# A change to a kernel

A Trainium2 kernel in Tile for eight cores. Each change is traced through the code before it is run; then its result is given, and at the end why.

## The inputs

From the reference program:

~~~python
D_MODEL = 2048
BATCH = 1
SEQ = 512
DEPTH = 2
D_FOURIER = D_MODEL // 4
FOURIER_GROUP = 128
N_FOURIER_GROUPS = D_FOURIER // FOURIER_GROUP
D_DIFF = D_MODEL // 2
DIFF_HEAD_DIM = 128
DIFF_HALF_DIM = DIFF_HEAD_DIM // 2
N_DIFF_HEADS = D_DIFF // DIFF_HEAD_DIM
D_GMLP = D_MODEL - D_FOURIER - D_DIFF
GMLP_GROUP = 128
N_GMLP_GROUPS = D_GMLP // GMLP_GROUP
CHUNK = 128
SPLIT_SIZES = (D_FOURIER, D_FOURIER, D_DIFF, D_DIFF, D_DIFF, D_DIFF, D_GMLP, D_GMLP, D_GMLP)
D_IN = sum(SPLIT_SIZES)
N_BUCKETS = 32
MAX_DISTANCE = 128
Q_BLOCK = 128
EPS = 1e-6
kernel_name = "hybrid_fourier_diffattn_sgu_encoder"
_drawn_inputs = setup_float32
def setup_float32(seed: int = 0) -> dict:
    key = jax.random.key(0)
    ks = jax.random.split(key, 13)
    nrm = jax.random.normal
    x = nrm(ks[0], (BATCH, SEQ, D_MODEL), jnp.float32)
    w_in = nrm(ks[1], (DEPTH, D_MODEL, D_IN), jnp.float32) * D_MODEL ** -0.5
    pre_gain = 1.0 + 0.02 * nrm(ks[2], (DEPTH, D_MODEL), jnp.float32)
    post_gain = 1.0 + 0.02 * nrm(ks[3], (DEPTH, D_MODEL), jnp.float32)
    w_fourier = nrm(ks[4], (DEPTH, D_FOURIER, D_FOURIER), jnp.float32) * D_FOURIER ** -0.5
    lambda_qk = 0.1 * nrm(ks[5], (DEPTH, 4, DIFF_HALF_DIM), jnp.float32)
    diff_out_gain = 1.0 + 0.02 * nrm(ks[6], (DEPTH, D_DIFF), jnp.float32)
    sg_v_gain = 1.0 + 0.02 * nrm(ks[7], (DEPTH, D_GMLP), jnp.float32)
    w_spatial = nrm(ks[8], (DEPTH, N_GMLP_GROUPS, CHUNK, CHUNK), jnp.float32) * CHUNK ** -0.5
    b_spatial = 1.0 + 0.02 * nrm(ks[9], (DEPTH, N_GMLP_GROUPS, CHUNK), jnp.float32)
    w_out = nrm(ks[10], (DEPTH, D_MODEL, D_MODEL), jnp.float32) * D_MODEL ** -0.5
    rel_bias = 0.5 * nrm(ks[11], (N_BUCKETS, N_DIFF_HEADS), jnp.float32)
    return {"x": x, "w_in": w_in, "pre_gain": pre_gain, "post_gain": post_gain,
            "w_fourier": w_fourier, "lambda_qk": lambda_qk, "diff_out_gain": diff_out_gain,
            "sg_v_gain": sg_v_gain, "w_spatial": w_spatial, "b_spatial": b_spatial,
            "w_out": w_out, "rel_bias": rel_bias}
def setup_float32(seed=0):
    import zlib
    import numpy as np
    out = dict(_drawn_inputs(seed))
    spreads = {}
    factors = {}
    for name, (base, spread) in spreads.items():
        noise = np.random.default_rng([zlib.crc32(name.encode()), seed]).standard_normal(out[name].shape)
        drawn = base * np.exp(spread * noise) if base else spread * noise
        out[name] = __import__('jax').numpy.asarray(drawn.astype(out[name].dtype))
    for name, factor in factors.items():
        out[name] = (out[name] * factor).astype(out[name].dtype)
    return out
def setup_inputs():
    return {k: jnp.asarray(v).astype(jnp.bfloat16) for k, v in setup_float32(0).items()}
~~~

## The kernel

This version passes the check below. Lines that stand in the diff are not repeated here, as marked.

~~~python
import math
import numpy as np
import ml_dtypes
import concourse.bass as bass
from concourse import mybir
BF = mybir.dt.bfloat16
F32 = mybir.dt.float32
ACT = mybir.ActivationFunctionType
ALU = mybir.AluOpType
AX = mybir.AxisListType
GROUPS = [list(range(8))]
EPS = 1e-6
def input_shard_spec():
    return {}
def _consts():
    bf = ml_dtypes.bfloat16
    n = np.arange(128)
    ang = 2 * np.pi * ((n[:, None] * n[None, :]) % 128) / 128
    cg, sg = np.cos(ang), np.sin(ang)
    cs = [np.concatenate([cg[:, h * 64:h * 64 + 64], -sg[:, h * 64:h * 64 + 64]], 1) for h in range(2)]
    rel = np.arange(1024) - 511
    a = np.abs(rel)
    large = 8 + np.array([int(np.floor(8 * math.log2(max(v, 1) / 8) / 4 + 1e-9)) if v >= 8 else 0 for v in a])
    bucket = np.where(rel > 0, 16, 0) + np.where(a < 8, a, np.minimum(large, 15))
    onehot = np.zeros((128, 1024))
    onehot[bucket[:1023], np.arange(1023)] = 1.0
    kc = np.concatenate([np.eye(128), cs[0], cs[1]], 1).astype(bf)
    oh = onehot[:32].astype(bf)
    s = np.arange(512)
    sang = 2 * np.pi * ((s[:, None] * s[None, :]) % 512) / 512
    c, sn = np.cos(sang).reshape(4, 128, 512), np.sin(sang).reshape(4, 128, 512)
    dft = np.stack([c, sn]).transpose(2, 0, 1, 3).reshape(128, 4096).astype(bf)
    return kc, oh, dft
def kernel(tc, ins, outs):
    nc = tc.nc
    kc_np, oh_np, dft_np = _consts()
    kc_d = nc.inline_tensor(kc_np, name="kconst")
    oh_d = nc.inline_tensor(oh_np, name="ohconst")
    dft_d = nc.inline_tensor(dft_np, name="dftconst")
    pid = nc.sync.partition_id()
    gpid = nc.gpsimd.partition_id()
    x = ins["x"]
    w_in, w_out = ins["w_in"], ins["w_out"]
    with (
        tc.sbuf_pool(name="const", bufs=1) as cp,
        tc.sbuf_pool(name="work", bufs=2) as wp,
        tc.psum_pool(name="ps", bufs=1) as pp,
        tc.tile_pool(name="dram", bufs=1, space=bass.MemoryType.DRAM) as dp,
# ... lines 49 to 56 stand in the diff
        xt = ct([128, 4, 2048], BF, "xt", tag="big")
        xv = x[0].rearrange("(t p) d -> p t d", p=128)
        W, Wo = [], []
        for l in range(2):
            share = {"vu1": "wq0", "g21": "wtk0", "bg1": "wk0"}
            W.append({n: ct([128, 16, 256 if n == "tk" else 128], BF, f"w{n}{l}", tag=share.get(f"{n}{l}"))
                      for n in ("k", "tk", "q", "vu", "g2", "bg")})
            Wo.append(ct([128, 2, 8, 256], BF, f"wo{l}"))
# ... lines 65 to 74 stand in the diff
            for n in names:
                if n in ("q", "k", "bg"):
                    load_cols(w[n], l, pid * 128 + {"q": 1024, "k": 2048, "bg": 4096}[n], 128)
                elif n == "tk":
                    load_cols(w[n][:, :, 128:192], l, pid * 64, 64)
                    load_cols(w[n][:, :, 0:128], l, pid * 128 + 3072, 128)
                    load_cols(w[n][:, :, 192:256], l, pid * 64 + 5632, 64)
                elif n == "vu":
                    load_cols(w[n][:, :, 0:64], l, oth * 64 + 5632, 64)
                    load_cols(w[n][:, :, 64:128], l, pid * 64 + 5120, 64)
                else:
                    load_cols(w[n][:, :, 0:64], l, pid * 64 + 512, 64)
                    load_cols(w[n][:, :, 64:128], l, pid * 64 + 6144, 64)
        def load_wo(l):
            o = w_out[l]
            col = bass.ds(pid * 256, 256)
# ... lines 91 to 130 stand in the diff
        ones_bf = ct([128, 128], BF, "ones_bf")
        nc.vector.memset(ones_bf[:], 1.0)
        ones_f = ct([128, 128], F32, "ones_f")
        nc.vector.memset(ones_f[:], 1.0)
        epst = ct([128, 1], F32, "epst")
# ... lines 136 to 143 stand in the diff
        pvp = pmm((128, 22), BF)
        nc.tensor.transpose(pvp[:], stg[:], ident[0:22, 0:22])
        pv = ct([128, 22], F32, "pv")
        nc.vector.tensor_copy(pv[:], pvp[:])
        def rsq(out, in_, scale):
            nc.scalar.activation(out, in_, ACT.Ln, scale=scale, bias=epst[0:in_.shape[0], :])
            nc.scalar.activation(out, out, ACT.Exp, scale=-0.5)
        rtok = [ct([128, 4], F32, f"rtok{l}") for l in range(2)]
        rbc = [ct([128, 512], F32, f"rbc{l}") for l in range(2)]
        xT = [ct([128, 16, 256], BF, f"xT{s}") for s in range(2)]
        hg = [ct([128, 8, 2, 256], BF, f"hg{s}", tag=f"xT{s}") for s in range(2)]
# ... lines 155 to 169 stand in the diff
            rp = pmm((128, 256))
            for u in range(2):
                dgx = wp.tile([128, 128], F32, name="dgx")
# ... lines 173 to 183 stand in the diff
            kT[l] = ct([128, 512], BF, f"kT{l}", tag="kT")
            v[l] = ct([128, 4, 128], BF, f"v{l}", tag="v")
            a[l] = ct([128, 4, 64], BF, f"a{l}", tag="a")
            vs[l] = ct([128, 4, 64], BF, f"vs{l}", tag="vs")
            vg[l] = ct([128, 4, 64], BF, f"vg{l}", tag="vg")
            vu[l] = ct([128, 512], BF, f"vu{l}", tag="vu")
            gt[l] = ct([128, 2, 2, 256], BF, f"gt{l}", tag="gt")
            sown[l] = ct([128, 4], F32, f"sown{l}", tag="sown")
            uvg[l] = ct([128, 8, 512], BF, f"uvg{l}", tag="big")
            yg[l] = [[ct([128, 8, 256], BF, f"yg{l}{s}{h}", tag=f"yg{s}{h}") for h in range(2)] for s in range(2)]
        def feat(n, l, s):
            ps = pmm((128, 256))
            for k in range(16):
                nc.tensor.matmul(ps[:], W[l][n][:, k, :], hT(l, k, s), start=(k == 0), stop=(k == 15))
            return ps
        def sl(s):
            return slice(s * 256, (s + 1) * 256)
        def p_k(l, s):
            ps = feat("k", l, s)
            nc.vector.tensor_tensor(kT[l][:, sl(s)], ps[:], rbc[l][:, sl(s)], op=ALU.mult)
        def p_q(l, s):
            ps = feat("q", l, s)
            nc.vector.scalar_tensor_tensor(qT[l][:, sl(s)], ps[:], 0.125, rbc[l][:, sl(s)], op0=ALU.mult, op1=ALU.mult)
        def p_tok(l, s):
            for t in (2 * s, 2 * s + 1):
                ps = pmm((128, 256))
                o = (t % 2) * 128
                for k in range(16):
                    nc.tensor.matmul(ps[:], hT(l, k, s)[:, o:o + 128], W[l]["tk"][:, k, :], start=(k == 0), stop=(k == 15))
                rt = rtok[l][:, t:t + 1]
                nc.scalar.activation(v[l][:, t, :], ps[:, 0:128], ACT.Copy, scale=rt)
                nc.vector.tensor_scalar(a[l][:, t, :], ps[:, 128:192], rt, None, op0=ALU.mult)
                nc.vector.tensor_scalar(vs[l][:, t, :], ps[:, 192:256], rt, None, op0=ALU.mult)
        def dft_seq(l):
            ps = pmm()
            for h in range(2):
# ... lines 220 to 285 stand in the diff
            for u in range(2):
                ts = slice(u * 128, (u + 1) * 128)
                nc.tensor.matmul(ps[64:128, ts], vg[l][:, 2 * s + u, :], wsT[l][:], start=True, stop=False)
# ... lines 289 to 296 stand in the diff
            nc.tensor.matmul(so[:], ones_bf[:], sqb[:], start=True, stop=True)
            og = wp.tile([128, 256], F32, name="og")
            nc.vector.scalar_tensor_tensor(og[:], o[:], gl[:, l:l + 1], gt[l][:, s, 1, :], op0=ALU.mult, op1=ALU.mult)
            ro = wp.tile([128, 256], F32, name="ro")
# ... lines 301 to 344 stand in the diff
                nc.tensor.matmul(ps[:, u:u + 1], st[:, u * 128:(u + 1) * 128], ones_bf[0:8, 0:1], start=True, stop=True)
            rsq(rtok[1][:, 2 * s:2 * s + 2], ps[:], 1.0 / 2048)
        def resid_tok(s):
            for j in range(2):
                ps = pmm((128, 256))
                for u in range(2):
                    t = 2 * s + u
# ... lines 352 to 391 stand in the diff
        for h in range(2):
            ps = pmm()
            nc.tensor.matmul(ps[:], relbb[:], oh[:, h * 512:(h + 1) * 512], start=True, stop=True)
            nc.vector.tensor_copy(drow[:, h * 512:(h + 1) * 512], ps[:])
        dscr = dp.tile([128, 1024], BF, name="dscr")
        gq.dma_start(out=dscr[:], in_=drow[:])
# ... lines 398 to 403 stand in the diff
        nc.vector.reduce_sum(lsum[:], lprod[:], axis=AX.X)
        lexp = ct([128, 2, 2], F32, "lexp")
        nc.scalar.activation(lexp[:], lsum[:], ACT.Exp)
        neglam = ct([128, 2], F32, "neglam")
        nc.vector.tensor_tensor(neglam[:], lexp[:, :, 1], lexp[:, :, 0], op=ALU.subtract)
        gl = ct([128, 2], F32, "gl")
        for l in range(2):
            li = 0.8 - 0.6 * math.exp(-0.3 * l)
            nc.vector.tensor_scalar(neglam[:, l:l + 1], neglam[:, l:l + 1], -li, None, op0=ALU.add)
            nc.vector.tensor_scalar(gl[:, l:l + 1], pv[:, 20 + l:21 + l], 1.0 - li, None, op0=ALU.mult)
        pgg = ct([128, 2], F32, "pgg")
        nc.vector.tensor_tensor(pgg[:], pv[:, 16:18], pv[:, 18:20], op=ALU.mult)
        wsT, pq = [], []
        for l in range(2):
            ps = pmm((128, 128), BF)
            nc.tensor.transpose(ps[:], ws[:, l, :], ident)
            t_ = ct([128, 128], BF, f"wsT{l}")
            nc.vector.tensor_copy(t_[:], ps[:])
            wsT.append(t_)
            pqt = ct([128, 8, 64], BF, f"pq{l}")
            ps = pmm((128, 8, 64))
            for r in range(8):
                nc.tensor.matmul(ps[:, r, :], kc[:, 128 + 128 * (r % 2):256 + 128 * (r % 2)], wf[:, l, r // 2, :], start=True, stop=True)
# ... lines 427 to 438 stand in the diff
        for j in range(2):
            ps = pmm((128, 512), BF)
            for t in range(4):
# ... lines 442 to 473 stand in the diff
~~~

## The check

Each version is built for the chip and then run in the instruction-level simulator with its race detector on. The run must end, and the outputs must be finite and agree with the reference within bounds. A version can fail by a data race, a semaphore race, a deadlock, NaN or inf, wrong values, a read of memory that it has not written, or a refusal by the build. The simulator fills memory that was never written with NaN and refuses most reads of bytes that still belong to an earlier tile. Tile gives a tile its slot at its first write; tiles of one tag take their slots in the order in which the code first writes them, while other ready work may be reordered; a deadlock over slots is found when the kernel is built.

## Change 1, to the kernel above

~~~diff
--- before.py
+++ after.py
@@ -49,8 +49,8 @@
     ):
         def ct(shape, dt, name, tag=None, bufs=1):
             return cp.tile(shape, dt, name=name, tag=tag or name, bufs=bufs)
-        def pmm(shape=(128, 512), dt=F32):
-            return pp.tile(list(shape), dt, name="pmm", tag="mm", bufs=2)
+        def pmm(shape=(128, 512), dt=F32, tag="mm"):
+            return pp.tile(list(shape), dt, name="p" + tag, tag=tag, bufs={"mm": 3, "lg": 2}[tag])
         kc = ct([128, 384], BF, "kc")
         nc.sync.dma_start(out=kc[:], in_=kc_d[:, :])
         ident = kc[:, 0:128]
@@ -65,10 +65,15 @@
         dft = ct([128, 2, 4, 512], BF, "dft")
         def load_x(t):
             nc.sync.dma_start(out=xt[:, t, :], in_=xv[:, t, :])
+        paced = []
         def load_cols(dst, l, col, n):
             v = w_in[l].rearrange("(t p) c -> p t c", p=128)
             for h in range(2):
-                nc.sync.dma_start(out=dst[:, h * 8:h * 8 + 8, :], in_=v[:, h * 8:h * 8 + 8, bass.ds(col, n)])
+                d = nc.sync.dma_start(out=dst[:, h * 8:h * 8 + 8, :], in_=v[:, h * 8:h * 8 + 8, bass.ds(col, n)])
+                if l == 1:
+                    if len(paced) >= 2:
+                        tc.add_manual_dep(d.ins, paced[-2].ins.name, mybir.DependencyInfo(mybir.DependencyClass.Sync, mybir.DependencyReason.DATA), reason="pace")
+                    paced.append(d)
         oth = pid + 1 - 2 * (pid % 2)
         def load_w(l, names):
             w = W[l]
@@ -91,40 +96,38 @@
             nc.sync.dma_start(out=Wo[l][0:64, 0, :, :], in_=o[0:512, :].rearrange("(r p) c -> p r c", p=64)[:, :, col])
             nc.sync.dma_start(out=Wo[l][64:128, 0, :, :], in_=o[1536:2048, :].rearrange("(r p) c -> p r c", p=64)[:, :, col])
             nc.sync.dma_start(out=Wo[l][:, 1, :, :], in_=o[512:1536, :].rearrange("(r p) c -> p r c", p=128)[:, :, col])
+        stg = ct([22, 128], BF, "stg")
+        nc.sync.dma_start(out=stg[0:16, :], in_=ins["pre_gain"][0].rearrange("(k p) -> k p", p=128))
         load_x(0)
+        nc.sync.dma_start(out=stg[16:18, :], in_=ins["pre_gain"][1].rearrange("(k p) -> k p", p=128)[bass.ds(pid * 2, 2), :])
+        nc.sync.dma_start(out=stg[18:20, :], in_=ins["post_gain"][0].rearrange("(k p) -> k p", p=128)[bass.ds(pid * 2, 2), :])
+        nc.sync.dma_start(out=stg[20:22, :], in_=ins["diff_out_gain"][:, bass.ds(pid * 128, 128)])
         load_x(1)
         load_w(0, ["k"])
         load_x(2)
         load_x(3)
-        load_w(0, ["tk", "q"])
+        load_w(0, ["tk"])
         nc.sync.dma_start(out=dft[:], in_=dft_d[:, :].rearrange("p (a t s) -> p a t s", a=2, t=4))
-        load_w(0, ["vu", "g2", "bg"])
+        load_w(0, ["q", "vu", "g2", "bg"])
         load_wo(0)
-        load_w(1, ["k", "tk", "q", "vu", "g2", "bg"])
-        load_wo(1)
-        stg = ct([22, 128], BF, "stg")
+        relb = ct([32, 1], BF, "relb")
         gq = nc.gpsimd
-        gq.dma_start(out=stg[0:16, :], in_=ins["pre_gain"][0].rearrange("(k p) -> k p", p=128))
-        gq.dma_start(out=stg[16:18, :], in_=ins["pre_gain"][1].rearrange("(k p) -> k p", p=128)[bass.ds(gpid * 2, 2), :])
-        gq.dma_start(out=stg[18:20, :], in_=ins["post_gain"][0].rearrange("(k p) -> k p", p=128)[bass.ds(gpid * 2, 2), :])
-        gq.dma_start(out=stg[20:22, :], in_=ins["diff_out_gain"][:, bass.ds(gpid * 128, 128)])
-        relb = ct([32, 1], BF, "relb")
         gq.dma_start(out=relb[:], in_=ins["rel_bias"][:, bass.ds(gpid, 1)])
         oh = ct([32, 1024], BF, "oh", tag="fin")
         gq.dma_start(out=oh[:], in_=oh_d[:, :])
-        lqk = ct([128, 2, 4, 64], BF, "lqk")
-        gq.dma_start(out=lqk[:], in_=ins["lambda_qk"][:, :, :].partition_broadcast(128))
         wf = ct([128, 2, 4, 64], BF, "wf")
         ws = ct([128, 2, 128], BF, "ws")
         bsr = ct([1, 2, 128], BF, "bsr")
         vgain = ct([128, 2, 64], BF, "vgain")
         pg1 = ct([128, 256], BF, "pg1")
         xown = ct([128, 4, 256], BF, "xown", tag="x1t")
+        lqk = ct([128, 2, 4, 64], BF, "lqk")
         for l in range(2):
             gq.dma_start(out=wf[:, l], in_=ins["w_fourier"][l].rearrange("(g p) c -> p g c", p=128)[:, :, bass.ds(gpid * 64, 64)])
             gq.dma_start(out=ws[:, l, :], in_=ins["w_spatial"][l, bass.ds(gpid // 2, 1), :, :].rearrange("a p q -> p (a q)"))
             gq.dma_start(out=bsr[:, l, :], in_=ins["b_spatial"][l, bass.ds(gpid // 2, 1), :])
             gq.dma_start(out=vgain[:, l, :], in_=ins["sg_v_gain"][l, bass.ds(gpid * 64, 64)].partition_broadcast(128))
+        gq.dma_start(out=lqk[:], in_=ins["lambda_qk"][:, :, :].partition_broadcast(128))
         gq.dma_start(out=pg1[:], in_=ins["post_gain"][1, bass.ds(gpid * 256, 256)].partition_broadcast(128))
         gq.dma_start(out=xown[:], in_=xv[:, :, bass.ds(gpid * 256, 256)])
         nc.scalar.preload_act_table_set("natural_log_exp_and_others")
@@ -136,8 +139,8 @@
         nc.vector.memset(epst[:], EPS)
         warm = ct([128, 512], BF, "warm", tag="rz")
         nc.vector.memset(warm[:], 0.0)
-        wps = pp.tile([128, 512], F32, name="wps", tag="z", bufs=2)
-        for i in range(12):
+        wps = pp.tile([128, 512], F32, name="wps", tag="z", bufs=1)
+        for i in range(8):
             nc.tensor.matmul(wps[:], ones_bf[:], warm[:], start=True, stop=True)
         identf = ct([128, 128], F32, "identf")
         nc.vector.tensor_copy(identf[:], ident)
@@ -155,15 +158,28 @@
         def hT(l, k, s):
             return xT[s][:, k, :] if l == 0 else hg[s][:, k // 2, k % 2, :]
         ss0 = ct([128, 4], F32, "ss0")
+        def sumsq(t):
+            if t % 2 == 0:
+                sq = W[1]["k"]
+                nc.scalar.activation(sq[:].rearrange("p k c -> p (k c)"), xt[:, t, :], ACT.Square, accum_out=ss0[:, t:t + 1])
+            else:
+                sq = W[1]["q"]
+                nc.vector.scalar_tensor_tensor(sq[:].rearrange("p k c -> p (k c)"), xt[:, t, :], 1.0, xt[:, t, :], op0=ALU.mult, op1=ALU.mult, accum_out=ss0[:, t:t + 1])
         def prep_x(s):
-            for t in (2 * s, 2 * s + 1):
-                sq = wp.tile([128, 2048], BF, name="sqx", tag="junk", bufs=1)
-                nc.scalar.activation(sq[:], xt[:, t, :], ACT.Square, accum_out=ss0[:, t:t + 1])
-            for d in range(16):
-                ps = pmm((128, 256), BF)
+            for b in range(4):
+                ps = pmm((128, 4, 256), BF, tag="mm" if b < 2 else "lg")
                 for u in range(2):
-                    nc.tensor.transpose(ps[:, u * 128:(u + 1) * 128], xt[:, 2 * s + u, d * 128:(d + 1) * 128], ident)
-                nc.vector.tensor_scalar(xT[s][:, d, :], ps[:], pv[:, d:d + 1], None, op0=ALU.mult)
+                    for d in range(4):
+                        dd = b * 4 + d
+                        nc.tensor.transpose(ps[:, d, u * 128:(u + 1) * 128], xt[:, 2 * s + u, dd * 128:(dd + 1) * 128], ident)
+                for d in range(4):
+                    dd = b * 4 + d
+                    if d % 2 == 0:
+                        nc.vector.tensor_scalar(xT[s][:, dd, :], ps[:, d, :], pv[:, dd:dd + 1], None, op0=ALU.mult)
+                    else:
+                        nc.scalar.activation(xT[s][:, dd, :], ps[:, d, :], ACT.Copy, scale=pv[:, dd:dd + 1])
+            for u in range(2):
+                sumsq(2 * s + u)
         def prep_r(s):
             ts = slice(2 * s, 2 * s + 2)
             rsq(rtok[0][:, ts], ss0[:, ts], 1.0 / 2048)
@@ -173,11 +189,11 @@
                 nc.vector.tensor_scalar(dgx[:], identf[:], rtok[0][:, 2 * s + u:2 * s + u + 1], None, op0=ALU.mult)
                 nc.tensor.matmul(rp[:, u * 128:(u + 1) * 128], ones_f[:], dgx[:], start=True, stop=True)
             nc.vector.tensor_copy(rbc[0][:, s * 256:(s + 1) * 256], rp[:])
-        def allgather(dst, src, pat="R p f -> S p R f"):
-            with tc.collective(replica_groups=GROUPS, shared_outs=[dst], sems=1) as cc:
-                (recv,) = cc.sems
-                inc = cc.remote_dma_broadcast_einops(dst, src, remote_sem=recv, repeat=pat)
-                cc.wait_inc(recv, inc, acquire=[dst])
+        def coll(stream, outs_):
+            return tc.collective(replica_groups=GROUPS, shared_outs=outs_, sems=len(outs_), stream=stream)
+        def bc(cc, i, dst, src, pat="R p f -> S p R f"):
+            inc = cc.remote_dma_broadcast_einops(dst, src, remote_sem=cc.sems[i], repeat=pat)
+            cc.wait_inc(cc.sems[i], inc, acquire=[dst])
         qT, kT, v, a, vs, vg, vu, gt, uvg, sown, yg = ({} for _ in range(11))
         for l in range(2):
             qT[l] = ct([128, 512], BF, f"qT{l}", tag="qT")
@@ -220,66 +236,78 @@
                 for t in range(4):
                     nc.tensor.matmul(ps[64 * h:64 * h + 64, :], a[l][:, t, :], dft[:, h, t, :], start=(t == 0), stop=(t == 3))
             uv = ct([128, 512], BF, f"uv{l}", tag="uv")
-            nc.vector.tensor_copy(uv[:], ps[:])
-            allgather(uvg[l][:], uv[:])
+            nc.vector.tensor_copy(uv[:, 0:256], ps[:, 0:256])
+            nc.scalar.copy(uv[:, 256:512], ps[:, 256:512])
+            with coll("u", [uvg[l][:]]) as cc:
+                bc(cc, 0, uvg[l][:], uv[:])
+        sqo = {}
         def p_vu(l, s):
             ps = feat("vu", l, s)
             nc.vector.tensor_tensor(vu[l][:, sl(s)], ps[:], rbc[l][:, sl(s)], op=ALU.mult)
-            sqo = wp.tile([64, 256], BF, name="sqo")
-            nc.scalar.activation(sqo[:], vu[l][0:64, sl(s)], ACT.Square)
+            sqo[l, s] = wp.tile([64, 256], BF, name="sqo")
+            nc.scalar.activation(sqo[l, s][:], vu[l][0:64, sl(s)], ACT.Square)
+            for t in (2 * s, 2 * s + 1):
+                jv = wp.tile([128, 64], BF, name="jv")
+                nc.vector.scalar_tensor_tensor(jv[:], vs[l][:, t, :], 1.0, vs[l][:, t, :], op0=ALU.mult, op1=ALU.mult, accum_out=sown[l][:, t:t + 1])
+        def p_vg(l, s):
             so = pmm((128, 2))
             so_ = sown[l][:, 2 * s:2 * s + 2]
             for u in range(2):
-                t = 2 * s + u
-                nc.tensor.matmul(so[:, u:u + 1], sqo[:, u * 128:(u + 1) * 128], ones_bf[0:64, 0:1], start=True, stop=True)
-                jv = wp.tile([128, 64], BF, name="jv")
-                nc.vector.scalar_tensor_tensor(jv[:], vs[l][:, t, :], 1.0, vs[l][:, t, :], op0=ALU.mult, op1=ALU.mult, accum_out=sown[l][:, t:t + 1])
+                nc.tensor.matmul(so[:, u:u + 1], sqo[l, s][:, u * 128:(u + 1) * 128], ones_bf[0:64, 0:1], start=True, stop=True)
             nc.vector.tensor_tensor(so_, so_, so[:], op=ALU.add)
             rsq(so_, so_, 1.0 / 128)
             for t in (2 * s, 2 * s + 1):
                 nc.vector.scalar_tensor_tensor(vg[l][:, t, :], vs[l][:, t, :], sown[l][:, t:t + 1], vgain[:, l, :], op0=ALU.mult, op1=ALU.mult)
-        def p_gates(l, s):
-            g = gt[l][:, s]
-            for h, n in enumerate(("g2", "bg")):
-                ps = feat(n, l, s)
-                nc.vector.tensor_tensor(g[:, h, :], ps[:], rbc[l][:, sl(s)], op=ALU.mult)
-            xc = wp.tile([128, 2, 256], F32, name="xc", tag="f5", bufs=3)
+        def p_gate(l, s, h):
+            g = gt[l][:, s, h, :]
+            ps = feat(("g2", "bg")[h], l, s)
+            nc.vector.tensor_tensor(g, ps[:], rbc[l][:, sl(s)], op=ALU.mult)
+            xc = wp.tile([128, 256], F32, name="xc", tag="f5", bufs=4)
             nc.vector.tensor_scalar(xc[:], g, -40.0, None, op0=ALU.max)
             nc.scalar.activation(xc[:], xc[:], ACT.Exp, scale=-1.0)
             nc.scalar.activation(xc[:], xc[:], ACT.Ln, bias=1.0)
-            sg = wp.tile([128, 2, 256], BF, name="sg")
+            sg = wp.tile([128, 256], BF, name="sg")
             nc.scalar.activation(sg[:], xc[:], ACT.Exp, scale=-1.0)
             nc.vector.tensor_tensor(g, g, sg[:], op=ALU.mult)
-            nc.vector.tensor_tensor(g[64:128, 0, :], g[64:128, 0, :], vu[l][64:128, sl(s)], op=ALU.mult)
-        def attn(l, s):
-            o = pp.tile([128, 256], F32, name="po", tag="o", bufs=1)
-            for u in range(2):
-                i = 2 * s + u
-                qs = slice(i * 128, (i + 1) * 128)
-                nl = wp.tile([128, 2, 512], F32, name="nl")
-                nm = wp.tile([128, 2], F32, name="nm")
-                p = wp.tile([128, 2, 512], BF, name="p")
-                sm = wp.tile([128, 2], F32, name="sm")
+            if h == 0:
+                nc.vector.tensor_tensor(g[64:128, :], g[64:128, :], vu[l][64:128, sl(s)], op=ALU.mult)
+        P = {}
+        def qk(l, i):
+            qs = slice(i * 128, (i + 1) * 128)
+            nl = wp.tile([128, 2, 512], F32, name="nl")
+            nm = wp.tile([128, 2], F32, name="nm")
+            p = wp.tile([128, 2, 512], BF, name="p")
+            sm = wp.tile([128, 2], F32, name="sm")
+            lgs = []
+            for c in range(2):
+                cs = slice(64 * c, 64 * c + 64)
+                lgs.append(pmm(tag="lg"))
+                nc.tensor.matmul(lgs[c][:], qT[l][cs, qs], kT[l][cs, :], start=True, stop=True)
+            for c in range(2):
+                nc.vector.tensor_tensor_reduce(nl[:, c, :], lgs[c][:], tb[:, 384 - 128 * i:896 - 128 * i], -1.0, 3e38, ALU.add, ALU.min, nm[:, c:c + 1])
+                nc.scalar.activation(p[:, c, :], nl[:, c, :], ACT.Exp, bias=nm[:, c:c + 1], scale=-1.0, accum_out=sm[:, c:c + 1])
+            nc.vector.reciprocal(sm[:], sm[:])
+            dg = wp.tile([128, 2, 128], BF, name="dg")
+            nc.vector.tensor_scalar(dg[:, 0, :], ident, sm[:, 0:1], None, op0=ALU.mult)
+            nc.vector.tensor_scalar(dg[:, 1, :], ident, sm[:, 1:2], neglam[:, l:l + 1], op0=ALU.mult, op1=ALU.mult)
+            P[l, i] = [p, dg]
+        def wt(l, i):
+            p, dg = P[l, i]
+            w = pp.tile([128, 4, 128], F32, name="pwt", tag="wt", bufs=1)
+            for kb in range(4):
                 for c in range(2):
-                    cs = slice(64 * c, 64 * c + 64)
-                    lg = pp.tile([128, 512], F32, name="lg", tag="lg", bufs=2)
-                    nc.tensor.matmul(lg[:], qT[l][cs, qs], kT[l][cs, :], start=True, stop=True)
-                    nc.vector.tensor_tensor_reduce(nl[:, c, :], lg[:], tb[:, 384 - 128 * i:896 - 128 * i], -1.0, 3e38, ALU.add, ALU.min, nm[:, c:c + 1])
-                    nc.scalar.activation(p[:, c, :], nl[:, c, :], ACT.Exp, bias=nm[:, c:c + 1], scale=-1.0, accum_out=sm[:, c:c + 1])
-                nc.vector.reciprocal(sm[:], sm[:])
-                dg = wp.tile([128, 2, 128], BF, name="dg")
-                nc.vector.tensor_scalar(dg[:, 0, :], ident, sm[:, 0:1], None, op0=ALU.mult)
-                nc.vector.tensor_scalar(dg[:, 1, :], ident, sm[:, 1:2], neglam[:, l:l + 1], op0=ALU.mult, op1=ALU.mult)
-                wt = pp.tile([128, 4, 128], F32, name="pwt", tag="wt", bufs=1)
-                for kb in range(4):
-                    for c in range(2):
-                        nc.tensor.matmul(wt[:, kb, :], p[:, c, kb * 128:(kb + 1) * 128], dg[:, c, :], start=(c == 0), stop=(c == 1))
-                wts = wp.tile([128, 4, 128], BF, name="wts")
-                nc.scalar.copy(wts[:], wt[:])
-                for kb in range(4):
-                    nc.tensor.matmul(o[:, u * 128:(u + 1) * 128], v[l][:, kb, :], wts[:, kb, :], start=(kb == 0), stop=(kb == 3))
-            return o
-        def y_ac(l, s):
+                    nc.tensor.matmul(w[:, kb, :], p[:, c, kb * 128:(kb + 1) * 128], dg[:, c, :], start=(c == 0), stop=(c == 1))
+            wts = wp.tile([128, 4, 128], BF, name="wts")
+            nc.scalar.copy(wts[:], w[:])
+            P[l, i] = wts
+        O = {}
+        def pv_(l, i):
+            s, u = i // 2, i % 2
+            if u == 0:
+                O[l, s] = pp.tile([128, 256], F32, name="po", tag="o", bufs=1)
+            for kb in range(4):
+                nc.tensor.matmul(O[l, s][:, u * 128:(u + 1) * 128], v[l][:, kb, :], P[l, i][:, kb, :], start=(kb == 0), stop=(kb == 3))
+        def y_ac(l, s, cc):
             ps = pmm((128, 256))
             for r in range(8):
                 nc.tensor.matmul(ps[0:64, :], pq[l][:, r, :], uvg[l][:, r, sl(s)], start=(r == 0), stop=(r == 7))
@@ -289,8 +317,9 @@
                 nc.tensor.matmul(ps[64:128, ts], ones_bf[0:1, 0:64], bsr[:, l, :], start=False, stop=True)
             yac = wp.tile([128, 256], BF, name="yac")
             nc.vector.tensor_tensor(yac[:], ps[:], gt[l][:, s, 0, :], op=ALU.mult)
-            allgather(yg[l][s][0][:], yac[:])
-        def y_b(l, s, o):
+            bc(cc, 0, yg[l][s][0][:], yac[:])
+        def y_b(l, s, cc):
+            o = O[l, s]
             sqb = wp.tile([128, 256], BF, name="sqb")
             nc.scalar.activation(sqb[:], o[:], ACT.Square)
             so = pmm((128, 256))
@@ -301,44 +330,57 @@
             rsq(ro[:], so[:], 1.0 / 128)
             yb = wp.tile([128, 256], BF, name="yb")
             nc.vector.tensor_tensor(yb[:], og[:], ro[:], op=ALU.mult)
-            allgather(yg[l][s][1][:], yb[:])
-        def pz():
-            return pp.tile([128, 512], F32, name="pz", tag="z", bufs=2)
-        def colsum(src, name):
+            bc(cc, 1, yg[l][s][1][:], yb[:])
+        def ycoll(l, s):
+            return coll(s, [yg[l][s][h][:] for h in range(2)])
+        Z = {}
+        def outp(l, s, h):
+            if h == 0:
+                Z[l, s] = pp.tile([128, 2, 256], F32, name="pz", tag="z", bufs=1)
+            z = Z[l, s]
+            for j in range(2):
+                js = slice(j * 128, (j + 1) * 128)
+                for r in range(8):
+                    y = yg[l][s][h][:, r, :]
+                    w = Wo[l][:, h, r, :]
+                    nc.tensor.matmul(z[:, j, :], w[:, js] if l == 0 else y[:, js], y if l == 0 else w,
+                                     start=(h == 0 and j == 0 and r == 0), stop=(h == 1 and r == 7), skip_group_check=True)
+        def colsum_a(src):
+            sq = wp.tile([128, 2, 256], BF, name="sqz")
+            nc.scalar.activation(sq[:], src, ACT.Square)
+            return sq
+        def colsum_b(sq, name, cc, i):
             ps = pmm((1, 256))
             for j in range(2):
-                sq = wp.tile([128, 256], BF, name="sqz")
-                nc.scalar.activation(sq[:], src[j], ACT.Square)
-                nc.tensor.matmul(ps[:], ones_bf[:, 0:1], sq[:], start=(j == 0), stop=(j == 1))
+                nc.tensor.matmul(ps[:], ones_bf[:, 0:1], sq[:, j, :], start=(j == 0), stop=(j == 1))
             s1 = wp.tile([1, 256], BF, name="s1")
             nc.vector.tensor_copy(s1[:], ps[:])
-            st = wp.tile([8, 256], BF, name=name)
-            allgather(st[:], s1[:], pat="R p f -> S (R p) f")
-            return st
+            bc(cc, i, ST[name][:], s1[:], pat="R p f -> S (R p) f")
+        ST = {}
+        def chaincoll(s):
+            for n in ("stz", "stx"):
+                ST[n + str(s)] = wp.tile([8, 256], BF, name=n)
+            return coll(s, [ST[f"stz{s}"][:], hg[s][:].rearrange("p r j f -> p r (j f)"), ST[f"stx{s}"][:]])
         def bcast_rsq(st, out):
             ps = pmm((128, 256))
             nc.tensor.matmul(ps[:], ones_bf[0:8, :], st[:], start=True, stop=True)
             rsq(out, ps[:], 1.0 / 2048)
-        def out0(s):
-            z = [pz() for _ in range(2)]
-            for h in range(2):
-                for j in range(2):
-                    for r in range(8):
-                        nc.tensor.matmul(z[j][:, 0:256], Wo[0][:, h, r, j * 128:(j + 1) * 128], yg[0][s][h][:, r, :],
-                                         start=(h == 0 and r == 0), stop=(h == 1 and r == 7))
-            st = colsum([zz[:, 0:256] for zz in z], "stz")
+        def xg_(s, cc):
+            z = Z[0, s]
             rz = wp.tile([128, 256], F32, name="rz_")
-            bcast_rsq(st, rz[:])
+            bcast_rsq(ST[f"stz{s}"], rz[:])
             xg = wp.tile([128, 2, 256], BF, name="xg")
+            zt = wp.tile([128, 2, 256], F32, name="zt")
             for j in range(2):
-                nc.vector.scalar_tensor_tensor(xg[:, j, :], z[j][:, 0:256], pgg[:, j:j + 1], rz[:], op0=ALU.mult, op1=ALU.mult)
+                nc.vector.scalar_tensor_tensor(xg[:, j, :], z[:, j, :], pgg[:, j:j + 1], rz[:], op0=ALU.mult, op1=ALU.mult)
                 nc.vector.tensor_tensor(xg[:, j, :], xg[:, j, :], xg0[:, j, sl(s)], op=ALU.add)
-            allgather(hg[s][:].rearrange("p r j f -> p r (j f)"), xg[:].rearrange("p j f -> p (j f)"))
+            bc(cc, 1, hg[s][:].rearrange("p r j f -> p r (j f)"), xg[:].rearrange("p j f -> p (j f)"))
             for j in range(2):
-                zt = wp.tile([128, 256], F32, name="zt")
-                nc.vector.scalar_tensor_tensor(zt[:], z[j][:, 0:256], pv[:, 18 + j:19 + j], rz[:], op0=ALU.mult, op1=ALU.mult)
-                nc.vector.tensor_tensor(x1[:, j, sl(s)], x1[:, j, sl(s)], zt[:], op=ALU.add)
-            st = colsum([x1[:, j, sl(s)] for j in range(2)], "stx")
+                nc.vector.scalar_tensor_tensor(zt[:, j, :], z[:, j, :], pv[:, 18 + j:19 + j], rz[:], op0=ALU.mult, op1=ALU.mult)
+                nc.vector.tensor_tensor(x1[:, j, sl(s)], x1[:, j, sl(s)], zt[:, j, :], op=ALU.add)
+            return colsum_a(x1[:, :, sl(s)])
+        def norm1(s):
+            st = ST[f"stx{s}"]
             bcast_rsq(st, rbc[1][:, sl(s)])
             ps = pmm((128, 2))
             for u in range(2):
@@ -352,40 +394,33 @@
                     nc.tensor.transpose(ps[:, u * 128:(u + 1) * 128], x1[:, j, t * 128:(t + 1) * 128], identf[:])
                 nc.vector.tensor_copy(x1t[:, 2 * s:2 * s + 2, j * 128:(j + 1) * 128], ps[:].rearrange("p (t f) -> p t f", t=2))
         ov = outs[0][0].rearrange("(t p) (r f) -> p t r f", p=128, r=8)
-        def out1(s):
-            z = [pz() for _ in range(2)]
-            for h in range(2):
+        def fin_(s):
+            z = Z[1, s]
+            sz = wp.tile([128, 2], F32, name="sz")
+            szg = wp.tile([128, 8, 2], F32, name="szg")
+            fing = ct([128, 8, 512], BF, f"fing{s}", tag=f"xT{s}")
+            with coll(s, [szg[:], fing[:]]) as cc:
                 for u in range(2):
-                    for r in range(8):
-                        nc.tensor.matmul(z[u][:, 0:256], yg[1][s][h][:, r, u * 128:(u + 1) * 128], Wo[1][:, h, r, :],
-                                         start=(h == 0 and r == 0), stop=(h == 1 and r == 7))
-            sz = wp.tile([128, 2], F32, name="sz")
-            for u in range(2):
-                junk = wp.tile([128, 256], BF, name="jz")
-                nc.scalar.activation(junk[:], z[u][:, 0:256], ACT.Square, accum_out=sz[:, u:u + 1])
-            szg = wp.tile([128, 8, 2], F32, name="szg")
-            allgather(szg[:], sz[:])
-            rzt = wp.tile([128, 2], F32, name="rzt")
-            nc.vector.reduce_sum(rzt[:], szg[:].rearrange("p r t -> p t r"), axis=AX.X)
-            rsq(rzt[:], rzt[:], 1.0 / 2048)
-            fin = ct([128, 2, 256], BF, f"fin{s}")
-            for u in range(2):
-                zt = wp.tile([128, 256], F32, name="ztt")
-                nc.vector.scalar_tensor_tensor(zt[:], z[u][:, 0:256], rzt[:, u:u + 1], pg1[:], op0=ALU.mult, op1=ALU.mult)
-                nc.vector.tensor_tensor(fin[:, u, :], x1t[:, 2 * s + u, :], zt[:], op=ALU.add)
-            fing = ct([128, 8, 512], BF, f"fing{s}", tag=f"xT{s}")
-            allgather(fing[:], fin[:].rearrange("p t f -> p (t f)"))
+                    junk = wp.tile([128, 256], BF, name="jz")
+                    nc.scalar.activation(junk[:], z[:, u, :], ACT.Square, accum_out=sz[:, u:u + 1])
+                bc(cc, 0, szg[:], sz[:])
+                rzt = wp.tile([128, 2], F32, name="rzt")
+                nc.vector.reduce_sum(rzt[:], szg[:].rearrange("p r t -> p t r"), axis=AX.X)
+                rsq(rzt[:], rzt[:], 1.0 / 2048)
+                fin = ct([128, 2, 256], BF, f"fin{s}")
+                for u in range(2):
+                    zt = wp.tile([128, 256], F32, name="ztt")
+                    nc.vector.scalar_tensor_tensor(zt[:], z[:, u, :], rzt[:, u:u + 1], pg1[:], op0=ALU.mult, op1=ALU.mult)
+                    nc.vector.tensor_tensor(fin[:, u, :], x1t[:, 2 * s + u, :], zt[:], op=ALU.add)
+                bc(cc, 1, fing[:], fin[:].rearrange("p t f -> p (t f)"))
             fv = fing[:].rearrange("p r (t f) -> p t r f", t=2)
             for u in range(2):
                 nc.sync.dma_start(out=ov[:, 2 * s + u], in_=fv[:, u])
+        pe_order = tc.manual_schedule(engines={mybir.EngineType.PE})
+        pe_order.__enter__()
         prep_x(0)
         prep_r(0)
         p_k(0, 0)
-        prep_x(1)
-        prep_r(1)
-        p_k(0, 1)
-        p_tok(0, 0)
-        p_tok(0, 1)
         relbb = ct([32, 128], BF, "relbb")
         nc.vector.tensor_copy(relbb[:], relb[:].to_broadcast([32, 128]))
         drow = ct([128, 1024], BF, "drow", tag="rz")
@@ -398,6 +433,11 @@
         tb = ct([128, 896], BF, "tb")
         dap = dscr[:]
         gq.dma_start(out=tb[:], in_=bass.AP(dap.tensor, dap.offset + 127, [[1023, 128], [1, 896]]))
+        prep_x(1)
+        prep_r(1)
+        p_k(0, 1)
+        p_tok(0, 0)
+        p_tok(0, 1)
         lprod = ct([128, 2, 2, 64], F32, "lprod")
         nc.vector.tensor_tensor(lprod[:], lqk[:, :, 0:4:2, :], lqk[:, :, 1:4:2, :], op=ALU.mult)
         lsum = ct([128, 2, 2], F32, "lsum")
@@ -427,12 +467,6 @@
             nc.scalar.activation(pqt[:], ps[:], ACT.Copy, scale=1.0 / 256)
             pq.append(pqt)
         dft_seq(0)
-        p_q(0, 0)
-        p_vu(0, 0)
-        p_gates(0, 0)
-        o = attn(0, 0)
-        y_ac(0, 0)
-        y_b(0, 0, o)
         x1 = ct([128, 2, 512], F32, "x1")
         xg0 = ct([128, 2, 512], BF, "xg0")
         x1t = ct([128, 4, 256], F32, "x1t", tag="x1t")
@@ -442,32 +476,93 @@
                 nc.tensor.transpose(ps[:, t * 128:(t + 1) * 128], xown[:, t, j * 128:(j + 1) * 128], ident)
             nc.vector.tensor_copy(x1[:, j, :], ps[:])
             nc.vector.tensor_scalar(xg0[:, j, :], ps[:], pv[:, 16 + j:17 + j], None, op0=ALU.mult)
-        out0(0)
-        p_q(0, 1)
+        p_q(0, 0)
+        p_vu(0, 0)
+        qk(0, 0)
+        p_gate(0, 0, 0)
+        p_vg(0, 0)
+        qk(0, 1)
+        wt(0, 0)
+        p_gate(0, 0, 1)
+        pv_(0, 0)
+        wt(0, 1)
+        with ycoll(0, 0) as cc:
+            y_ac(0, 0, cc)
+            pv_(0, 1)
+            p_q(0, 1)
+            y_b(0, 0, cc)
+        load_w(1, ["k", "tk", "q"])
+        load_w(1, ["bg"])
         p_vu(0, 1)
-        p_gates(0, 1)
-        o = attn(0, 1)
-        y_ac(0, 1)
-        y_b(0, 1, o)
-        p_k(1, 0)
+        outp(0, 0, 0)
+        qk(0, 2)
+        outp(0, 0, 1)
+        with chaincoll(0) as cc:
+            sq = colsum_a(Z[0, 0][:])
+            p_gate(0, 1, 0)
+            colsum_b(sq, "stz0", cc, 0)
+            p_vg(0, 1)
+            qk(0, 3)
+            wt(0, 2)
+            p_gate(0, 1, 1)
+            pv_(0, 2)
+            sq = xg_(0, cc)
+            wt(0, 3)
+            colsum_b(sq, "stx0", cc, 2)
+        load_w(1, ["vu", "g2"])
+        load_wo(1)
+        with ycoll(0, 1) as cc:
+            y_ac(0, 1, cc)
+            pv_(0, 3)
+            norm1(0)
+            p_k(1, 0)
+            y_b(0, 1, cc)
+        p_q(1, 0)
+        outp(0, 1, 0)
+        outp(0, 1, 1)
+        with chaincoll(1) as cc:
+            sq = colsum_a(Z[0, 1][:])
+            p_vu(1, 0)
+            colsum_b(sq, "stz1", cc, 0)
+            p_gate(1, 0, 0)
+            sq = xg_(1, cc)
+            p_gate(1, 0, 1)
+            colsum_b(sq, "stx1", cc, 2)
         p_tok(1, 0)
-        out0(1)
-        p_q(1, 0)
-        p_vu(1, 0)
-        p_gates(1, 0)
+        resid_tok(0)
+        p_vg(1, 0)
+        norm1(1)
+        p_tok(1, 1)
         p_k(1, 1)
-        p_tok(1, 1)
         dft_seq(1)
-        resid_tok(0)
         resid_tok(1)
-        o = attn(1, 0)
-        y_ac(1, 0)
-        y_b(1, 0, o)
-        out1(0)
+        qk(1, 0)
         p_q(1, 1)
+        qk(1, 1)
+        wt(1, 0)
         p_vu(1, 1)
-        p_gates(1, 1)
-        o = attn(1, 1)
-        y_ac(1, 1)
-        y_b(1, 1, o)
-        out1(1)
+        pv_(1, 0)
+        wt(1, 1)
+        with ycoll(1, 0) as cc:
+            y_ac(1, 0, cc)
+            pv_(1, 1)
+            qk(1, 2)
+            p_gate(1, 1, 0)
+            y_b(1, 0, cc)
+        p_vg(1, 1)
+        qk(1, 3)
+        wt(1, 2)
+        p_gate(1, 1, 1)
+        outp(1, 0, 0)
+        pv_(1, 2)
+        wt(1, 3)
+        outp(1, 0, 1)
+        fin_(0)
+        with ycoll(1, 1) as cc:
+            y_ac(1, 1, cc)
+            pv_(1, 3)
+            y_b(1, 1, cc)
+        outp(1, 1, 0)
+        outp(1, 1, 1)
+        fin_(1)
+        pe_order.__exit__(None, None, None)
~~~

### Trace

1. The hunks in order.
   - Pools: `pmm` gains a `tag`, with `bufs={"mm": 3, "lg": 2}`.
   - `load_cols`: manual deps between layer 1 weight DMAs.
   - Loads: `stg` moves from gpsimd to sync, and the layer 1 loads move later. `lqk` moves down.
   - Warm-up: tag `z` drops to `bufs=1`, with 8 matmuls.
   - `sumsq` and `prep_x`: scratch in `W[1]["k"]` and `W[1]["q"]`; batched transposes in `mm` and `lg`.
   - `allgather` becomes `coll` and `bc`, with up to three semaphores and streams "u", 0 and 1.
   - `p_vu` splits into `p_vu` and `p_vg`; `p_gates` becomes `p_gate` with h; `attn` becomes `qk`, `wt` and `pv_`.
   - `out0` and `out1` become `outp`, `colsum_a/b`, `xg_`, `norm1` and `fin_`, with `Z[l, s]` as one bank.
   - The main sequence is reordered under `manual_schedule` of PE.

2. PSUM space. The banks are `mm` 3, `lg` 2, `wt` 1, `o` 1 and `z` 1, which makes 8. The largest tiles, among them `(128, 4, 256)` BF, `[128, 2, 256]` F32 and `(128, 8, 64)` F32, take 2048 B. Each fits one bank, so 8 of 8 are used.

3. `outp` accumulation: does j=1 survive without its own start? The start is `(h == 0 and j == 0 and r == 0)`. By the Trainium skill's PSUM page, a first matmul clears the written-bits of the whole 2 KiB bank in the quadrants it writes, here all four. At j=1, r=0 the bits of columns 256 to 511 are clear, so that matmul overwrites; r=1 to 7 add. At h=1 both halves have their bits set and add. A second start at j=1 would have cleared j=0's bits, and none is given. The sum is right in both layers, and the operand swap for l=1 gives token rows with 256 columns across j, as `fin_` reads them.

4. `prep_x`: eight 128-column bf16 transposes per bank, in even unit-step runs, and nothing accumulates. Readers are VectorE and ScalarE, both allowed to read PSUM. b=0,1 use `mm` and b=2,3 use `lg`; at `prep_x(1)` the `lg` slots wait only for the evacuations of `prep_x(0)`.

5. Scratch in `W[1]["k"]` and `W[1]["q"]`: 16*128 = 2048 elements, equal to a row of `xt[:, t, :]`. The real weights arrive by `load_w(1, ["k", "tk", "q"])`, which stands after `sumsq`, so the tracked write-after-write on the same tile orders them. `bg1` takes `wk0` after both `p_k(0, s)`; `vu1` takes `wq0` after `p_q(0, 1)`; `g21` takes `wtk0` after `p_tok(0, 1)`. No slot waits on a later reader.

6. Pacing: `paced[-2]` exists from the third layer 1 DMA on, and is an earlier DMA. Which way the manual edge points is settled by the builder and not by a printed line; read as "later waits for earlier", it closes no cycle.

7. PE order against one-buffer tags. `o`: `O[0,0]` is read in `y_b(0, 0, cc)`, before `pv_(0, 2)` first writes `O[0,1]`; `O[1,0]` begins after `y_b(0, 1, cc)`, and `O[1,1]` at `pv_(1, 2)` after `y_b(1, 0, cc)`. `z`: `Z[0,1]` begins after `xg_(0, cc)`, `Z[1,0]` after `xg_(1, cc)`, `Z[1,1]` after `fin_(0)`. `p` and `dg` have two slots: `qk(0, 2)` follows `wt(0, 0)`, and `qk(1, 3)` follows `wt(1, 1)`. No PE instruction waits for a later one.

8. Collective outputs. `hg[0]` takes the slot of `xT[0]`, whose last reader is `p_gate(0, 0, 1)`, before `chaincoll(0)`. `hg[1]` needs `xT[1]` finished; `p_gate(0, 1, 1)` lies inside `chaincoll(0)`, before `chaincoll(1)`. `fing` of s=0 and s=1 follow the last `feat` reads of `hg`. `stz` and `stx` have two slots for two calls. Each collective has one semaphore index per broadcast: 0,1 in `ycoll`; 0,1,2 in `chaincoll`. The internals of `tc.collective` are not printed.

9. The reorder needs a producer check for each split helper.
   - `y_ac(l, s)` needs `p_vg(l, s)` and `p_gate(l, s, 0)`: for (0,0), (0,1), (1,0), (1,1) both are earlier.
   - `y_b(l, s)` needs `p_gate(l, s, 1)`: earlier in all four.
   - `norm1(0)` precedes `p_k(1, 0)`, so `rbc[1]` and `rtok[1]` columns of s=0 exist.
   - `pv_(1, 0)` needs all of `v[1]`: both `p_tok(1, *)` precede it.

10. `p_vu` now reads more than its own projection: `nc.vector.scalar_tensor_tensor(jv[:], vs[l][:, t, :], 1.0, vs[l][:, t, :], ...)`. Who writes `vs[l]`? Only `nc.vector.tensor_scalar(vs[l][:, t, :], ps[:, 192:256], rt, ...)` in `p_tok(l, s)`. Trips:
   - (0,0): `p_tok(0, 0)` and `p_tok(0, 1)` run before `dft_seq(0)`, and `p_vu(0, 0)` follows. Good.
   - (0,1): same producers, good.
   - (1,0): `p_vu(1, 0)` is called inside `with chaincoll(1) as cc:`, between `colsum_a` and `colsum_b(sq, "stz1", cc, 0)`. The first `p_tok(1, 0)` stands after that block ends, on the line following `colsum_b(sq, "stx1", cc, 2)`.
   - (1,1): `p_tok(1, 1)` precedes `p_vu(1, 1)`. Good.

11. Could something else fill `vs[1][:, 0:2, :]` first? `vs[1]` is `ct([128, 4, 64], BF, f"vs{l}", tag="vs")`, a separate tile from `vs[0]`, in a one-slot tag. No other printed line writes it, and the old sequence called `p_tok(1, 0)` ahead of `p_vu(1, 0)`. Dependency tracking follows code order: the read at t=0 has no earlier write to wait for, and the later write becomes a write after this read. Reordering therefore cannot rescue it.

12. What the read meets. `vs[1]` has no slot before its first write, and the one `vs` slot belongs to `vs[0]`, last read by `p_vg(0, 1)`. The read therefore touches a tile with no written bytes, or the earlier tile's bytes. If it ran, the bad sum of squares would go through `accum_out=sown[l][:, t:t + 1]` into `rsq` and `vg[1]`. The half from the PE, `sqo`, is sound, as `vu[1]` is written just above.

13. Weighing: space, accumulation, slot order and collective buffers close on printed lines. The read of `vs[1]` in `p_vu(1, 0)` before `p_tok(1, 0)` is certain on every schedule and is met before any output. It is a read of a never-written tile. A deadlock at build, from a tile whose read precedes its allocation, is a lesser possibility, and NaN downstream would be only a consequence. The forecast is an unwritten read.

Verdict before the run: it reads memory that it has not written, or goes out of bounds (chance of passing: 3 in 100).

### Result

The version read memory that it had not written, or went out of bounds.

~~~text
concourse.bass_interp.WorkerFailure: Worker process crashed during simulation: 1 (exit code 1), 2 (exit code 1), 3 (exit code 1), 4 (exit code 1), 5 (exit code 1), 6 (exit code 1), 7 (exit code 1), 8 (exit code 1)
Worker 1 raised RuntimeError: Attempt to read data for sbuf tensor vs1_233 (id: 66) accessed memory that's potentially conflicting with
- vs0_219 (line 51, id: 52)
(The other workers' errors are in this exception's `raised`, and on stderr.)
~~~

## Trying a fix

Steps 10 to 12 found it: vs1_233 is vs[1], read by jv in p_vu(1, 0) before p_tok(1, 0). vs0_219, allocated by ct at line 51, is vs[0], whose bytes occupy the single "vs" slot. Moving the jv loop into p_vg puts every trip behind its producer.

~~~diff
--- before.py
+++ after.py
@@ -247,8 +247,8 @@
             sqo[l, s] = wp.tile([64, 256], BF, name="sqo")
             nc.scalar.activation(sqo[l, s][:], vu[l][0:64, sl(s)], ACT.Square)
+        def p_vg(l, s):
             for t in (2 * s, 2 * s + 1):
                 jv = wp.tile([128, 64], BF, name="jv")
                 nc.vector.scalar_tensor_tensor(jv[:], vs[l][:, t, :], 1.0, vs[l][:, t, :], op0=ALU.mult, op1=ALU.mult, accum_out=sown[l][:, t:t + 1])
-        def p_vg(l, s):
             so = pmm((128, 2))
             so_ = sown[l][:, 2 * s:2 * s + 2]
~~~

All four p_vg calls follow the matching p_tok, and jv still fills sown before the PE half is added. The PE order, tile sizes and buffer counts stay as they were. sown[1] is first written after p_vg(0, 1) has finished with sown[0]. The main risk is a second fault, in the later layer 1 code or the collectives, that the crash hid; the printed order shows none. Chance of passing: 82 in 100.

The patched version passed the check.

The pass confirms that moving the `jv` loop into `p_vg` removes the refused read; the patched version was not run on a chip. The patch cures the fault, since the sum is now formed from written `vs[1]`. It gives up forming that sum in `p_vu`, ahead of `p_vg`. Calling `p_tok(1, 0)` before `with chaincoll(1) as cc:` would also put the writer first. The pacing and the collective streams were not tested alone.

## Why change 1 failed

The rule comes from the checker: most reads of bytes that still belong to an earlier tile are refused, this one among them. A tile takes its slot at its first write, and dependencies follow code order, so a read placed ahead of the only writer has nothing to wait for.

Before the change the order of the calls protected the same `jv` lines: `p_tok(1, 0)` ran before `p_vu(1, 0)`.

A chip would be harmed too: by code order the sum is formed from bytes that are not layer 1's `vs`, and it scales `vg[1]` through `sown`. This was not tried on a chip.

The trace in hindsight. The forecast was right. Step 10 decided it, and steps 11 and 12 added the slot shared with `vs[0]`, which the message confirms. Step 10 is wrong in one word: "`p_vu` now reads more than its own projection" makes the read new, but `p_vu` held the same `jv` line before the change; what changed is the place of the call.

Step 6 left the edge direction of `add_manual_dep` to the builder, and step 8 left the internals of `tc.collective` open. The patched version keeps both and passes, so neither fails this check; the pass does not show which way the edge points. The deadlock named in step 13 as a lesser possibility did not occur: the build produced a program.

To carry over. When calls are reordered, whether or not a helper is split, list every tile each helper reads and find its writer before each call, per layer; a one-slot tag shared by layers leaves the previous layer's tile under an early read.
